# A change to a kernel

A Trainium2 kernel in raw Bass for eight cores. Each change is traced through the code before it is run; then its result is given, and at the end why.

## The inputs

From the reference program:

~~~python
D_MODEL = 1024
BATCH = 8
SEQ = 4096
DEPTH = 1
HEAD_DIM = 64
MIX_WIDTH = D_MODEL
ATTN_WIDTH = MIX_WIDTH // 2
SGU_WIDTH = MIX_WIDTH - ATTN_WIDTH
N_Q_HEADS = ATTN_WIDTH // HEAD_DIM
N_KV_HEADS = 2
Q_PER_KV = N_Q_HEADS // N_KV_HEADS
KV_WIDTH = N_KV_HEADS * HEAD_DIM
N_SGU_HEADS = 8
SGU_HEAD_DIM = SGU_WIDTH // N_SGU_HEADS
WINDOW = 128
BLOCK = 128
CHUNK = 128
NORM_EPS = 1e-5
NEG_INF = -1e30
SPLIT_SIZES = (ATTN_WIDTH, KV_WIDTH, KV_WIDTH, ATTN_WIDTH, SGU_WIDTH, SGU_WIDTH, SGU_WIDTH)
IN_WIDTH = sum(SPLIT_SIZES)
kernel_name = "hybrid_swa_sink_gmlp_parallel_heads"
def setup_inputs(seed: int = 0) -> dict:
    key = jax.random.key(seed)
    ks = jax.random.split(key, 12)
    f32 = jnp.float32
    x = jax.random.normal(ks[0], (BATCH, SEQ, D_MODEL), f32)
    norm_g = 1.0 + 0.02 * jax.random.normal(ks[1], (DEPTH, D_MODEL), f32)
    w_in = jax.random.normal(ks[2], (DEPTH, D_MODEL, IN_WIDTH), f32) * D_MODEL ** -0.5
    b_in = 0.02 * jax.random.normal(ks[3], (DEPTH, IN_WIDTH), f32)
    attn_sinks = 0.5 * jax.random.normal(ks[4], (DEPTH, N_Q_HEADS), f32)
    sgu_ln_g = 1.0 + 0.02 * jax.random.normal(ks[5], (DEPTH, SGU_WIDTH), f32)
    sgu_ln_b = 0.02 * jax.random.normal(ks[6], (DEPTH, SGU_WIDTH), f32)
    sgu_w = jax.random.normal(ks[7], (DEPTH, N_SGU_HEADS, CHUNK, CHUNK), f32) * CHUNK ** -0.5
    sgu_b = 1.0 + 0.02 * jax.random.normal(ks[8], (DEPTH, N_SGU_HEADS, CHUNK), f32)
    w_out = jax.random.normal(ks[9], (DEPTH, MIX_WIDTH, D_MODEL), f32) * MIX_WIDTH ** -0.5
    b_out = 0.02 * jax.random.normal(ks[10], (DEPTH, D_MODEL), f32)
    final_norm_g = 1.0 + 0.02 * jax.random.normal(ks[11], (D_MODEL,), f32)
    return {"x": x, "norm_g": norm_g, "w_in": w_in, "b_in": b_in,
            "attn_sinks": attn_sinks, "sgu_ln_g": sgu_ln_g, "sgu_ln_b": sgu_ln_b,
            "sgu_w": sgu_w, "sgu_b": sgu_b, "w_out": w_out, "b_out": b_out,
            "final_norm_g": final_norm_g}
~~~

## The kernel

This version passes the check below. Parts that the changes do not touch are left out, as marked.

~~~python
from contextlib import ExitStack
import itertools
import numpy as np
import ml_dtypes
import concourse.bass as bass
import concourse.mybir as mybir
from concourse.bass_utils import run_bass_kernel_spmd
F32 = mybir.dt.float32
BF16 = mybir.dt.bfloat16
AF = mybir.ActivationFunctionType
ALU = mybir.AluOpType
D = 1024
T = 4096
NCORES = 8
NT = T // 128
NS = T // 512
EPS = 1e-5
NCB = 22
CB_U, CB_VS, CB_ZS, CB_ZA, CB_Q, CB_K, CB_V = 0, 4, 8, 12, 16, 20, 21
# ... lines 20 to 26 left out
LAST_PARTS = (512, 384, 128)
def build_program():
# ... lines 29 to 45 left out
    def out_rows(n):
        return out_d[n * 128:(n + 1) * 128, :]
    with ExitStack() as es:
        def sb(name, shape, dt):
            return es.enter_context(nc.sbuf_tensor(name, list(shape), dt))
        def sem(name):
            return es.enter_context(nc.semaphore(name))
        w_all = sb("w_all", [128, NCB, 8, 128], BF16)
        w_out = sb("w_out_bf", [128, 8, D], BF16)
        xa = sb("xa", [128, 4, D], F32)
        xe = sb("xe", [128, 4, D], F32)
        xn = sb("xn", [128, 3, D], BF16)
# ... lines 58 to 66 left out
        PT = sb("PT", [128, 2, 1536], BF16)
        ET = sb("ET", [128, 2, 1536], BF16)
        LR = sb("LR", [128, 2, 512], F32)
# ... lines 70 to 76 stand in the diff
        WT = sb("WT_bf", [128, 8, 128], BF16)
        Cmat = sb("Cmat", [128, 4, 128], F32)
        pa = sb("pack_a_sb", [128, PA_W], F32)
        pb = sb("pack_b_sb", [128, PB_W], F32)
        bout = sb("bout_sb", [128, D], F32)
        gf = sb("gf_sb", [128, D], F32)
        nh = sb("neghalf", [128, 4], F32)
        eps_t = sb("eps_t", [128, 1], F32)
        dmy = sb("dmy", [128, 32], F32)
        st_ss = sb("st_ss", [128, 2, 4], F32)
        st_ms = sb("st_ms", [128, 2, 4], F32)
# ... lines 88 to 92 left out
        st_fs = sb("st_fs", [128, 4], F32)
        st_fm = sb("st_fm", [128, 4], F32)
        st_fr = sb("st_fr", [128, 4], F32)
# ... lines 96 to 98 left out
        ident = pa[:, PA_ID:PA_W].bitcast(BF16)
        sinks = pb[:, PB_SINK:PB_SINK + 4]
        lnb, lng = pb[:, PB_LNB:PB_LNB + 4], pb[:, PB_LNG:PB_LNG + 4]
# ... lines 102 to 107 stand in the diff
        s_sc, s_pv, s_et, s_ln, s_er = sem("s_sc"), sem("s_pv"), sem("s_et"), sem("s_ln"), sem("s_er")
        s_mk, s_fd, s_za, s_ma, s_ms = sem("s_mk"), sem("s_fd"), sem("s_za"), sem("s_ma"), sem("s_ms")
        s_uz, s_gv, s_bn, s_mv, s_ve, s_lr, s_vl = (sem(n) for n in ("s_uz", "s_gv", "s_bn", "s_mv", "s_ve", "s_lr", "s_vl"))
        s_sqx, s_msx, s_rsx, s_xna, s_xnd = (sem(n) for n in ("s_sqx", "s_msx", "s_rsx", "s_xna", "s_xnd"))
        s_bo, s_sqo, s_fm, s_fr, s_y, s_yd, s_yl = (sem(n) for n in ("s_bo", "s_sqo", "s_fm", "s_fr", "s_y", "s_yd", "s_yl"))
        s_wd, s_wp, s_init, s_zero, s_WT, s_es, s_cm = (sem(n) for n in ("s_wd", "s_wp", "s_init", "s_zero", "s_WT", "s_es", "s_cm"))
        s_gfm, s_root, s_end, s_lasty = sem("s_gfm"), sem("s_root"), sem("s_end"), sem("s_lasty")
        d_xa = [sem(f"d_xa{i}") for i in range(4)]
        d_xe = [sem(f"d_xe{i}") for i in range(4)]
        d_mx = [sem(f"d_mx{i}") for i in range(4)]
        d_xt = [sem(f"d_xt{i}") for i in range(4)]
        d_wo = [sem(f"d_wo{i}") for i in range(8)]
        d_pa, d_pb, d_bvs, d_wT, d_bsB, d_bout, d_gf = (sem(n) for n in ("d_pa", "d_pb", "d_bvs", "d_wT", "d_bsB", "d_bout", "d_gf"))
        d_o = [sem(f"d_o{i}") for i in range(4)]
        d_end, d_end0 = [sem(f"d_end{i}") for i in range(1, 5)], sem("d_end0")
        at, used = {}, [0] * 8
        def bank(b):
            return pp[:, b, :]
        def stage(cb):
            i = cb % 8
            return xe[:, i, :] if i < 4 else mix32[:, (i - 4) * D:(i - 3) * D]
        def landed(cb):
            i = cb % 8
            return (d_xe[i] if i < 4 else d_mx[i - 4]), 16 * (cb // 8 + 1)
        def converted(cb):
            if cb in POOL_W:
                return s_wp, POOL_W.index(cb) + 1
# ... lines 135 to 143 left out
        def tensor(e):
            issued = {"scores": 0, "products": 0}
            def banks_free(banks):
                for b in banks:
                    if used[b]:
                        e.wait_ge(done[b], used[b])
            def take(name, b):
                used[b] += 1
                at[name] = (b, used[b])
                if used[b] > 1:
                    e.wait_ge(done[b], used[b] - 1)
# ... lines 155 to 175 left out
            def need_xT(st, tt):
                if st < 2:
                    b, k = at["T", st, tt]
                    e.wait_ge(done[b], k)
# ... lines 180 to 278 left out
            def mix(st, jj, b):
                take((f"mix{jj}", st), b)
                if jj == 0:
                    e.wait_ge(s_vl, 4 * st + 4)
                for pc in range(4):
                    for hh in range(2):
                        i = e.matmul(bank(b)[hh * 64:(hh + 1) * 64, pc * 128:(pc + 1) * 128], lhsT=vln[:, pc, (2 * jj + hh) * 64:(2 * jj + hh + 1) * 64],
                                     rhs=WT[:, 2 * jj + hh, :], start=(pc == 0), stop=True, skip_group_check=True)
                i.then_inc(full[b], 1)
# ... lines 288 to 306 left out
            def half_out(n, hf, b):
                out(n, hf, b, 512 * hf, 512)
# ... lines 309 to 380 left out
            for st in range(1, NS - 1):
# ... lines 382 to 391 left out
                mix(st, 0, 7)
                if st > 1:
                    fm("q1", x1, CB_Q + 1, 6)
                    fm("q2", x1, CB_Q + 2, 0)
# ... lines 396 to 416 stand in the diff
                mix(st, 3, 7)
                half_out(o + 3, 1, 6)
                fm("u0", x1, CB_U, 0)
                fm("u1", x1, CB_U + 1, 1)
                vs(x1, 0, 7)
                fm("u2", x1, CB_U + 2, 2)
                vs(x1, 1, 3)
                fm("u3", x1, CB_U + 3, 6)
# ... lines 425 to 434 left out
            st, o = NS - 1, 4 * (NS - 2)
            n = 4 * st
            half_out(o, 0, 6)
            scores(n + 1)
            products(n)
# ... lines 440 to 461 stand in the diff
            out(n + 3, 0, 0, 0, 512)
            out(n + 3, 1, 7, 512, 384)
            out(n + 3, 2, 6, 896, 128)
        def scalar(e):
            warmed = itertools.count(1)
# ... lines 467 to 470 left out
            def into_junk(which):
                if squared["last"]:
                    e.wait_ge(s_sqx if squared["last"] == "x" else s_sqo, squared[squared["last"]])
                squared[which] += 1
                squared["last"] = which
            def square_x(st, tt):
                e.wait_ge(d_xa[tt], 16 * (st + 1))
                into_junk("x")
                e.activation(out=junk[:], in_=xa[:, tt, :], func=AF.Square, accum_out=st_ss[:, st % 2, tt:tt + 1]).then_inc(s_sqx, 1)
            def scale_x(tt):
                e.wait_ge(s_rsx, rsx_of(0, tt))
                if tt == 3:
                    b, k = at["T", 0, 0]
                    e.wait_ge(full[b], k)
                e.activation(out=xn[:, tt % 3, :], in_=xa[:, tt, :], func=AF.Copy, scale=st_rs[:, 0, tt:tt + 1]).then_inc(s_xna, 1)
            def copy_T(st, tt):
                b, k = at["T", st, tt]
                e.wait_ge(full[b], k)
                e.activation(out=wide(st, tt), in_=bank(b).bitcast(BF16).rearrange("p (c t) -> p c t", c=8), func=AF.Copy).then_inc(done[b], 1)
            def fm(name, st, cb, dst, func):
                b, k = at[name, st]
                e.wait_ge(full[b], k)
                e.activation(out=dst, in_=bank(b), func=func, bias=bias_fm[:, cb:cb + 1]).then_inc(done[b], 1)
# ... lines 494 to 498 left out
            def gelu_u(st, c):
                if st:
                    e.wait_ge(s_ms, 4 * (st - 1) + c + 1)
                fm(f"u{c}", st, CB_U + c, uT[:, c, :], AF.Gelu)
            def gelu_vs(st, tt):
                b, k = at[f"vs{tt}", st]
                e.wait_ge(done[b], k)
                vb = tt
                e.activation(out=vs_f[:, vb, :], in_=vs_f[:, vb, :], func=AF.Gelu).then_inc(s_gv, 1)
            def silu_zs(st, c):
                if st:
                    e.wait_ge(s_uz, 4 * (st - 1) + c + 1)
                fm(f"zs{c}", st, CB_ZS + c, zsT[:, c, :], AF.Silu)
            def silu_za(st, c):
                if st and c == 0:
                    e.wait_ge(s_za, 4 * st)
                fm(f"za{c}", st, CB_ZA + c, zaT[:, c, :], AF.Silu)
            def exp_s(n):
# ... lines 517 to 519 left out
                e.activation(out=ET[:, n % 2, :].rearrange("p (g b) -> p g b", g=2),
                             in_=pp[:, S_BANK:S_BANK + 4, :].rearrange("p (g a) b -> p g (a b)", g=2)[:, :, 0:768], func=AF.Exp,
                             scale=0.125).then_inc(s_et, 1)
            def inverse(n):
                lb = n % 2
                e.wait_ge(s_pv, n + 1)
                if n > 1:
                    e.wait_ge(s_ma, n - 1)
                for c in range(4):
                    i = e.activation(out=LR[:, lb, c * 128:(c + 1) * 128].rearrange("p (h q) -> p h q", h=2),
                                     in_=pp[:, V_BANK:V_BANK + 2, 256 + c * 64:256 + (c + 1) * 64], func=AF.Ln, bias=esink[:, c:c + 1])
                i.then_inc(s_ln, 1)
                e.wait_ge(s_ln, n + 1)
                e.activation(out=LR[:, lb, :], in_=LR[:, lb, :], func=AF.Exp, scale=-1.0).then_inc(s_er, 1)
            def square_o(n, buf):
                for hf in range(2):
                    b, k = at[f"o{hf}", n]
                    e.wait_ge(done[b], k)
                into_junk("o")
                e.activation(out=junk[:], in_=buf[:, n % 4, :], func=AF.Square, accum_out=st_fs[:, n % 4:n % 4 + 1]).then_inc(s_sqo, 1)
# ... lines 540 to 587 left out
            square_x(2, 0)
            square_x(2, 1)
            inverse(2)
            square_x(2, 2)
            square_x(2, 3)
            inverse(3)
# ... lines 594 to 600 left out
            gelu_u(1, 3)
            gelu_vs(1, 3)
            warm(AF.Silu)
# ... lines 604 to 617 stand in the diff
                    q(x1, 1)
                exp_s(n + 1)
                inverse(n)
# ... lines 621 to 648 stand in the diff
                gelu_u(x1, 3)
# ... lines 650 to 691 stand in the diff
            for i, (c0, width) in enumerate(((0, 512), (512, 384))):
                b, k = at[f"o{i}", LAST]
# ... lines 694 to 707 stand in the diff
                e.wait_ge(s, v)
                e.tensor_tensor(out=w_all[:, cb, :, :], in0=stage(cb).rearrange("p (k c) -> p k c", k=8),
                                in1=gcol.unsqueeze(2).to_broadcast([128, 8, 128]), op=ALU.mult).then_inc(s_wd, 1)
            def scale_x(st, tt):
                e.wait_ge(s_rsx, rsx_of(st, tt))
                if st:
                    ot, ow = (st, 0) if tt == 3 else (st - 1, tt or 3)
                    if ot > 1:
                        e.wait_ge(d_xt[ow], 16 * (ot - 1))
                    else:
                        b, k = at["T", ot, ow]
                        e.wait_ge(full[b], k)
                e.tensor_scalar(out=xn[:, tt % 3, :], in0=xa[:, tt, :], scalar1=st_rs[:, st % 2, tt:tt + 1], scalar2=None,
                                op0=ALU.mult).then_inc(s_xnd, 1)
            def copy_T(st, tt):
                b, k = at["T", st, tt]
                e.wait_ge(full[b], k)
                e.tensor_copy(out=wide(st, tt), in_=bank(b).bitcast(BF16).rearrange("p (c t) -> p c t", c=8)).then_inc(done[b], 1)
            def q(st, c):
                b, k = at[f"q{c}", st]
                e.wait_ge(full[b], k)
                e.tensor_scalar(out=qT[:, st % 2, c, :], in0=bank(b), scalar1=bias_fm[:, CB_Q + c:CB_Q + c + 1], scalar2=None,
                                op0=ALU.add).then_inc(done[b], 1)
            def v(st):
# ... lines 732 to 734 left out
                e.tensor_tensor(out=v_r[:, ks:ks + 4, :], in0=bank(b).rearrange("p (a c) -> p a c", a=4),
                                in1=bv_bc.unsqueeze(1).to_broadcast([128, 4, 128]), op=ALU.add).then_inc(done[b], 1)
            def vs_bias(st, tt):
# ... lines 738 to 741 left out
                e.tensor_tensor(out=vs_f[:, tt, :], in0=bank(b), in1=bvs[:], op=ALU.add).then_inc(done[b], 1)
# ... lines 743 to 750 left out
            def vs_norm(st, tt):
# ... lines 752 to 756 left out
                e.tensor_scalar(out=vln[:, tt, :], in0=vs_f[:, t % 4, :], scalar1=st_mv[:, t % 4, 0:1], scalar2=st_lr[:, t % 4:t % 4 + 1],
                                op0=ALU.subtract, op1=ALU.mult).then_inc(s_vl, 1)
            def gate(st, c):
                b, k = at[f"u{c}", st]
                e.wait_ge(done[b], k)
                b, k = at[f"zs{c}", st]
                e.wait_ge(done[b], k)
                e.tensor_tensor(out=uT[:, c, :], in0=uT[:, c, :], in1=zsT[:, c, :], op=ALU.mult).then_inc(s_uz, 1)
            def mixed(st, jj):
                b, k = at[f"mix{jj}", st]
                t = 4 * st + jj
                e.wait_ge(full[b], k)
                if t > 1:
                    e.wait_ge(s_ms, t - 1)
                e.scalar_tensor_tensor(out=sgt[:, jj % 2, :].rearrange("p (c t) -> p c t", c=4), in0=bank(b).rearrange("p (c t) -> p c t", c=4),
                                       scalar=lng[:, jj:jj + 1], in1=Cmat[:, jj, :].unsqueeze(1).to_broadcast([128, 4, 128]),
                                       op0=ALU.mult, op1=ALU.add).then_inc(done[b], 1)
            def mask(n):
                e.wait_ge(s_et, n + 1)
                if n > 1:
                    e.wait_ge(s_pv, n - 1)
                to, of = (t[:, n % 2, :].rearrange("p (i c q) -> p i c q", i=6, c=4) for t in (PT, ET))
                m = mask6.rearrange("p (i q) -> p i q", i=6).unsqueeze(2).to_broadcast([128, 6, 4, 64])
                e.tensor_tensor(out=to, in0=of, in1=m, op=ALU.mult).then_inc(s_mk, 1)
            def fold(n):
                e.wait_ge(s_mk, n + 1)
                for rows, where in ((slice(64, 128), BLK_X), (slice(0, 64), BLK_Y)):
                    to, z = (t[rows, n % 2, :].rearrange("p (i q) -> p i q", i=6) for t in (ET, PT))
                    pick, rest = (slice(w[0], w[1] + 1, w[1] - w[0]) for w in (where, BLK_Z))
                    e.tensor_tensor(out=to[:, pick], in0=z[:, pick], in1=z[:, rest], op=ALU.add).then_inc(s_fd, 1)
            def gated(n):
                st, j, lb = n // 4, n % 4, n % 2
                e.wait_ge(s_za, n + 1)
                if st > 1 and j == 0:
                    b, k = at["o1", 4 * (st - 2) + 3]
                    e.wait_ge(full[b], k)
                e.tensor_tensor(out=mixT[:, st % 2, 0:4, j * 128:(j + 1) * 128].rearrange("p c (h q) -> p h c q", h=2),
                                in0=pp[:, V_BANK:V_BANK + 2, 0:256].rearrange("p h (c q) -> p h c q", c=4),
                                in1=LR[:, lb, :].rearrange("p (c h q) -> p h c q", c=4, h=2), op=ALU.mult).then_inc(s_ma, 1)
            def residual(n, hf, buf, c0, width):
                b, k = at[f"o{hf}", n]
                if hf == 0:
                    e.wait_ge(s_bo, n + 1)
                e.wait_ge(full[b], k)
                e.tensor_tensor(out=buf[:, n % 4, c0:c0 + width], in0=bank(b)[:, 0:width], in1=buf[:, n % 4, c0:c0 + width],
                                op=ALU.add).then_inc(done[b], 1)
            def halves(n, hf):
                residual(n, hf, xe if n < NT - 4 else xa, 512 * hf, 512)
            def with_bias(n):
                if n < NT - 4:
                    e.wait_ge(d_xe[n % 4], 48 + 16 * (n // 4 + 1))
                    if n == 0:
                        e.wait_ge(d_bout, 16)
                    e.tensor_tensor(out=xe[:, n % 4, :], in0=xe[:, n % 4, :], in1=bout[:], op=ALU.add).then_inc(s_bo, 1)
                else:
                    e.wait_ge(s_xnd, 3 + n - 4)
                    e.tensor_tensor(out=xa[:, n % 4, :], in0=xa[:, n % 4, :], in1=bout[:], op=ALU.add).then_inc(s_bo, 1)
            def normed(n):
                if n == 0:
                    e.wait_ge(d_gf, 16)
# ... lines 817 to 822 stand in the diff
                        b, k = at[f"za{c}", 0]
                        e.wait_ge(done[b], k)
                e.wait_ge(s_er, n + 1)
                e.tensor_tensor(out=LR[:, n % 2, :].rearrange("p (c q) -> p c q", c=4), in0=LR[:, n % 2, :].rearrange("p (c q) -> p c q", c=4),
                                in1=zaT[:, :, n * 128:(n + 1) * 128], op=ALU.mult).then_inc(s_za, 1)
            def WT_bf():
                e.wait_ge(d_wT, 16)
                e.wait_ge(d_pb, 16)
                e.tensor_tensor(out=WT[:], in0=stage_wT, in1=mask_c.unsqueeze(1).to_broadcast([128, 8, 128]), op=ALU.mult).then_inc(s_WT, 1)
            def Cmat_of():
                b, k = at["cmat"]
                e.wait_ge(d_bsB, 16)
                e.wait_ge(full[b], k)
                for jj in range(4):
                    i = e.scalar_tensor_tensor(out=Cmat[:, jj, :], in0=bank(b)[:, jj * 128:(jj + 1) * 128], scalar=lnb[:, jj:jj + 1],
                                               in1=Cmat[:, jj, :], op0=ALU.mult, op1=ALU.add)
                i.then_inc(done[b], 1)
# ... lines 840 to 930 left out
            scale_x(2, 3)
# ... lines 932 to 940 left out
            with_bias(0)
            with_bias(1)
            for st in range(1, NS - 1):
                n, o, x1 = 4 * st, 4 * (st - 1), st + 1
                more = st + 2 < NS
                q(x1, 0)
# ... lines 947 to 985 stand in the diff
                vs_aggr(x1, 0)
                vs_bias(x1, 1)
                normed(o + 3)
# ... lines 989 to 1002 stand in the diff
                vs_aggr(x1, 3)
                with_bias(n)
# ... lines 1005 to 1007 left out
                with_bias(n + 1)
                gate(x1, 2)
# ... lines 1010 to 1077 stand in the diff
                                   op0=ALU.mult, op1=ALU.mult).then_inc(s_yd, 1)
        def gpsimd(e):
            def convert(cb):
                s, v = landed(cb)
                e.wait_ge(s, v)
                e.tensor_tensor(out=w_all[:, cb, :, :], in0=stage(cb).rearrange("p (k c) -> p k c", k=8),
                                in1=gcol.unsqueeze(2).to_broadcast([128, 8, 128]), op=ALU.mult).then_inc(s_wp, 1)
            def rstd_x(st, a, b):
                e.wait_ge(s_sqx, 4 * st + b)
                par, k = st % 2, rsx_of(st, a)
                e.tensor_scalar(out=st_ms[:, par, a:b], in0=st_ss[:, par, a:b], scalar1=1.0 / D, scalar2=EPS, op0=ALU.mult,
                                op1=ALU.add).then_inc(s_msx, 1)
                e.wait_ge(s_msx, k)
                e.tensor_tensor(out=st_rs[:, par, a:b], in0=st_ms[:, par, a:b], in1=nh[:, 0:b - a], op=ALU.pow).then_inc(s_rsx, 1)
            def rstd_vs(st, tt):
# ... lines 1093 to 1095 left out
                e.tensor_scalar(out=st_ve[:, v:v + 1], in0=st_mv[:, v, 1:2], scalar1=1.0, scalar2=EPS, op0=ALU.mult,
                                op1=ALU.add).then_inc(s_ve, 1)
                e.wait_ge(s_ve, t + 1)
                e.tensor_tensor(out=st_lr[:, v:v + 1], in0=st_ve[:, v:v + 1], in1=nh[:, 0:1], op=ALU.pow).then_inc(s_lr, 1)
            def rstd_o(n):
                s = n % 4
                e.wait_ge(s_sqo, n + 1)
                e.tensor_scalar(out=st_fm[:, s:s + 1], in0=st_fs[:, s:s + 1], scalar1=1.0 / D, scalar2=EPS, op0=ALU.mult,
                                op1=ALU.add).then_inc(s_fm, 1)
                e.wait_ge(s_fm, n + 1)
                e.tensor_tensor(out=st_fr[:, s:s + 1], in0=st_fm[:, s:s + 1], in1=nh[:, 0:1], op=ALU.pow).then_inc(s_fr, 1)
            def sgu(st, jj):
                b, k = at[f"mix{jj}", st]
                if st > 1 and jj == 0:
                    ob, ok = at["o1", 4 * (st - 2) + 3]
                    e.wait_ge(full[ob], ok)
                e.wait_ge(s_uz, 4 * st + jj + 1)
                e.wait_ge(done[b], k)
                e.tensor_tensor(out=mixT[:, st % 2, 4 + jj, :], in0=sgt[:, jj % 2, :], in1=uT[:, jj, :], op=ALU.mult).then_inc(s_ms, 1)
            def gates(n):
                st, j, lb = n // 4, n % 4, n % 2
                if j == 0:
                    for c in range(4):
                        b, k = at[f"za{c}", st]
                        e.wait_ge(done[b], k)
                e.wait_ge(s_er, n + 1)
                e.tensor_tensor(out=LR[:, lb, :].rearrange("p (c q) -> p c q", c=4), in0=LR[:, lb, :].rearrange("p (c q) -> p c q", c=4),
                                in1=zaT[:, :, j * 128:(j + 1) * 128], op=ALU.mult).then_inc(s_za, 1)
# ... lines 1124 to 1157 left out
            sgu(0, 0)
            sgu(0, 1)
            rstd_x(2, 0, 4)
            sgu(0, 2)
            sgu(0, 3)
            rstd_vs(1, 0)
            rstd_vs(1, 1)
            rstd_vs(1, 2)
# ... lines 1166 to 1183 stand in the diff
                rstd_vs(x1, 1)
                rstd_vs(x1, 2)
# ... lines 1186 to 1219 stand in the diff
                    s, v = (s_xnd, tt + 1) if st == 1 and tt < 2 else (s_xna, tt - 1) if st == 1 else (s_xnd, 3 + 4 * (st - 2) + tt)
                    e.wait_ge(s, v)
                e.dma_start(out=xa[:, tt, :], in_=x_rows(4 * st + tt)).then_inc(d_xa[tt], 16)
            def load_w(cb):
                if cb >= 8:
                    s, v = converted(cb - 8)
                    e.wait_ge(s, v)
                e.dma_start(out=stage(cb), in_=win_d[cb]).then_inc(landed(cb)[0], 16)
            def load_xe(n):
# ... lines 1229 to 1234 left out
                e.dma_start(out=xe[:, s, :], in_=x_rows(n)).then_inc(d_xe[s], 16)
            def turn(st, tt):
                if tt == 0:
                    b, k = at["v" if st == 2 else "za3", st - 2]
                    e.wait_ge(full[b], k)
                e.wait_ge(s_xnd, 3 + 4 * (st - 1) + tt)
                e.dma_start_transpose(out=wide(st, tt), in_=xn[:, tt % 3, :]).then_inc(d_xt[tt], 16)
            def store(n):
                e.wait_ge(s_y, n + 1)
                e.dma_start(out=out_rows(n), in_=xe[:, n % 4, :]).then_inc(d_o[n % 4], 16)
            for tt in range(4):
                load_x(0, tt)
            for cb in range(NCB):
# ... lines 1248 to 1250 left out
                if cb in X1_BEHIND:
                    load_x(1, X1_BEHIND.index(cb))
                if cb == 14:
# ... lines 1254 to 1257 left out
            e.dma_start(out=bout[:], in_=bout_d).then_inc(d_bout, 16)
# ... lines 1259 to 1261 left out
            e.dma_start(out=gf[:], in_=gf_d).then_inc(d_gf, 16)
            for tt in range(4):
                load_x(2, tt)
            load_xe(2)
            load_xe(3)
            for tt in range(4):
                turn(2, tt)
# ... lines 1269 to 1303 stand in the diff
                e.wait_ge(d_o[s], 16 * (NS - 1))
                e.wait_ge(d_end[s], 16)
            e.wait_ge(d_end0, 16)
# ... lines 1307 to 1313 left out
def _host_layout(inp):
# ... lines 1315 to 1318 left out
    cols = np.concatenate([np.arange(1280, 2816), 768 + hp, hp, np.arange(512, 768)])
    w_p = w_in[:, cols].reshape(8, 128, NCB, 128).transpose(2, 1, 0, 3).reshape(NCB, 128, D)
# ... lines 1321 to 1358 left out
~~~

## The check

Each version is built for the chip and then run in the instruction-level simulator with its race detector on. The run must end, and the outputs must be finite and agree with the reference within bounds. A version can fail by a data race, a semaphore race, a deadlock, NaN or inf, wrong values, a read of memory that it has not written, or a refusal by the build. The simulator fills memory that was never written with NaN and refuses most reads of bytes that still belong to an earlier tile.

## Change 1, to the kernel above

~~~diff
--- before.py
+++ after.py
@@ -70,7 +70,6 @@
         mixT = sb("mixT", [128, 2, 8, 512], BF16)
         sgt = sb("sgt", [128, 2, 512], F32)
         junk = sb("junk", [128, D], BF16)
-        last_y = sb("last_y", [128, LAST_PARTS[-1]], F32)
         ones64 = sb("ones64", [128, 64], BF16)
         esink = sb("esink", [128, 4], F32)
         bvs = sb("bvs_sb", [128, 512], F32)
@@ -102,6 +101,7 @@
         bv_bc = pb[:, PB_BV:PB_BV + 128]
         mask6, mask_c = pb[:, PB_MK:PB_MC].bitcast(BF16), pb[:, PB_MC:PB_W].bitcast(BF16)
         mix32 = mixT[:].bitcast(F32).rearrange("p a b c -> p (a b c)")
+        last_x, last_y = sgt[:, 0, :], sgt[:, 1, 0:LAST_PARTS[-1]]
         stage_wT = LR[:].rearrange("p a (h t) -> p (a h) t", t=128)
         full = [sem(f"full{b}") for b in range(8)]
         done = [sem(f"done{b}") for b in range(8)]
@@ -396,21 +396,21 @@
                 if st == 1:
                     for k in range(8):
                         e.wait_ge(d_wo[k], 16)
-                half_out(o, 0, 0 if st == 1 else 7)
+                half_out(o, 0, 1)
                 half_out(o, 1, 6)
                 scores(n + 2)
                 products(n + 1)
                 mix(st, 1, 7)
                 fm("q3", x1, CB_Q + 3, 6)
                 fm("k", x1, CB_K, 0)
-                half_out(o + 1, 0, 7)
+                half_out(o + 1, 0, 1)
                 half_out(o + 1, 1, 6)
                 scores(n + 3)
                 products(n + 2)
                 mix(st, 2, 7)
                 values(x1, 6)
                 half_out(o + 2, 0, 0)
-                half_out(o + 2, 1, 7)
+                half_out(o + 2, 1, 1)
                 half_out(o + 3, 0, 6)
                 scores(n + 4)
                 products(n + 3)
@@ -440,22 +440,22 @@
             mix(st, 0, 7)
             half_out(o, 1, 6)
             half_out(o + 1, 0, 0)
+            mix(st, 1, 7)
             half_out(o + 1, 1, 6)
             scores(n + 2)
             products(n + 1)
-            mix(st, 1, 7)
+            mix(st, 2, 7)
             half_out(o + 2, 0, 6)
-            mix(st, 2, 0)
-            half_out(o + 2, 1, 7)
+            half_out(o + 2, 1, 0)
+            mix(st, 3, 7)
             half_out(o + 3, 0, 6)
             scores(n + 3)
             products(n + 2)
-            mix(st, 3, 7)
-            half_out(o + 3, 1, 6)
+            half_out(o + 3, 1, 7)
             half_out(n, 0, 0)
-            half_out(n, 1, 7)
-            half_out(n + 1, 0, 6)
+            half_out(n, 1, 6)
             products(n + 3)
+            half_out(n + 1, 0, 7)
             half_out(n + 1, 1, 1)
             half_out(n + 2, 0, 2)
             half_out(n + 2, 1, 3)
@@ -604,14 +604,18 @@
             silu_zs(1, 0)
             silu_zs(1, 1)
             silu_zs(1, 2)
+            square_x(3, 0)
             silu_zs(1, 3)
+            square_x(3, 1)
             silu_za(1, 0)
             silu_za(1, 1)
+            square_x(3, 2)
             silu_za(1, 2)
             silu_za(1, 3)
+            square_x(3, 3)
             for st in range(1, NS - 1):
                 n, o, x1 = 4 * st, 4 * (st - 1), st + 1
-                more = st + 2 < NS
+                more = st + 3 < NS
                 warm(AF.Exp)
                 if st == 1:
                     exp_s(n)
@@ -621,28 +625,21 @@
                 if st > 1:
                     q(x1, 1)
                 q(x1, 2)
-                if more:
-                    square_x(st + 2, 0)
-                    square_x(st + 2, 1)
                 exp_s(n + 2)
                 inverse(n + 1)
                 q(x1, 3)
                 square_o(o, xe)
                 k(x1)
-                if more:
-                    square_x(st + 2, 2)
                 exp_s(n + 3)
                 inverse(n + 2)
-                if more:
-                    square_x(st + 2, 3)
                 square_o(o + 1, xe)
                 exp_s(n + 4)
                 inverse(n + 3)
+                square_o(o + 2, xe)
                 warm(AF.Gelu)
-                square_o(o + 2, xe)
                 gelu_u(x1, 0)
+                square_o(o + 3, xe)
                 gelu_u(x1, 1)
-                square_o(o + 3, xe)
                 gelu_vs(x1, 0)
                 gelu_u(x1, 2)
                 gelu_vs(x1, 1)
@@ -650,42 +647,45 @@
                 gelu_vs(x1, 2)
                 gelu_vs(x1, 3)
                 warm(AF.Silu)
-                for c in range(4):
-                    silu_zs(x1, c)
-                for c in range(4):
-                    silu_za(x1, c)
+                silu_zs(x1, 0)
+                silu_zs(x1, 1)
+                if more:
+                    square_x(st + 3, 0)
+                silu_zs(x1, 2)
+                if more:
+                    square_x(st + 3, 1)
+                silu_zs(x1, 3)
+                if more:
+                    square_x(st + 3, 2)
+                silu_za(x1, 0)
+                silu_za(x1, 1)
+                if more:
+                    square_x(st + 3, 3)
+                silu_za(x1, 2)
+                silu_za(x1, 3)
             st, o = NS - 1, 4 * (NS - 2)
             n = 4 * st
             warm(AF.Exp)
             exp_s(n + 1)
             inverse(n)
+            square_o(o, xe)
             exp_s(n + 2)
             inverse(n + 1)
-            square_o(o, xe)
             square_o(o + 1, xe)
             exp_s(n + 3)
             inverse(n + 2)
             square_o(o + 2, xe)
             square_o(o + 3, xe)
+            inverse(n + 3)
             square_o(n, xa)
-            inverse(n + 3)
             tail_scalar(e, square_o)
-        def root(e, s, sq, bias, count):
+        def root(e, s, sq, bias):
             e.activation(out=st_fr[:, s:s + 1], in_=sq, func=AF.Ln, scale=1.0 / D, bias=bias).then_inc(s_root, 1)
-            e.wait_ge(s_root, 2 * count - 1)
+            e.wait_ge(s_root, 1)
             e.activation(out=st_fr[:, s:s + 1], in_=st_fr[:, s:s + 1], func=AF.Exp, scale=-0.5).then_inc(s_root, 1)
-        def scaled(n):
-            cb = CB_U + 2 * (NT - 1 - n)
-            return w_all[:, cb:cb + 2, :, :].rearrange("p a k c -> p (a k c)").bitcast(F32)
         LAST = NT - 1
         def tail_scalar(e, square_o):
-            e.wait_ge(s_sqo, NT - 3)
-            root(e, 0, st_fs[:, 0:1], eps_t[:, 0:1], 1)
             square_o(NT - 3, xa)
-            e.wait_ge(s_sqo, NT - 2)
-            root(e, 1, st_fs[:, 1:2], eps_t[:, 0:1], 2)
-            e.wait_ge(s_gfm, 1)
-            e.activation(out=scaled(NT - 4), in_=scaled(NT - 4), func=AF.Copy, scale=st_fr[:, 0:1]).then_inc(s_yl, 1)
             square_o(NT - 2, xa)
             par = LAST % 2
             e.wait_ge(s_sqo, NT - 1)
@@ -694,14 +694,17 @@
                 e.wait_ge(done[b], k)
                 e.activation(out=junk[:, c0:c0 + width], in_=xa[:, 3, c0:c0 + width], func=AF.Square,
                              accum_out=st_ms[:, par, i:i + 1]).then_inc(s_sqo, 1)
+            e.wait_ge(s_gfm, 1)
+            e.wait_ge(s_fr, NT - 2)
+            e.activation(out=xa[:, 1, :], in_=xa[:, 1, :], func=AF.Copy, scale=st_fr[:, 1:2]).then_inc(s_yl, 1)
             e.wait_ge(s_sqo, NT + 1)
-            e.wait_ge(s_end, 3)
-            root(e, 3, st_ms[:, par, 1:2], st_fm[:, 3:4], 3)
-            e.wait_ge(s_gfm, 4)
-            e.wait_ge(s_root, 6)
-            e.activation(out=scaled(LAST)[:, 0:512], in_=scaled(LAST)[:, 0:512], func=AF.Copy, scale=st_fr[:, 3:4]).then_inc(s_yl, 1)
+            e.wait_ge(s_end, 2)
+            root(e, 3, st_ms[:, par, 1:2], st_fm[:, 3:4])
+            e.wait_ge(s_gfm, 2)
+            e.wait_ge(s_root, 2)
+            e.activation(out=last_x, in_=last_x, func=AF.Copy, scale=st_fr[:, 3:4]).then_inc(s_yl, 1)
             e.wait_ge(s_yl, 2)
-            e.dma_start(out=out_rows(LAST)[:, 0:512], in_=scaled(LAST)[:, 0:512]).then_inc(d_end0, 16)
+            e.dma_start(out=out_rows(LAST)[:, 0:512], in_=last_x).then_inc(d_end0, 16)
         def vector(e):
             def convert(cb):
                 s, v = landed(cb)
@@ -817,6 +820,10 @@
                 e.wait_ge(s_fr, n + 1)
                 e.scalar_tensor_tensor(out=xe[:, n % 4, :], in0=xe[:, n % 4, :], scalar=st_fr[:, n % 4:n % 4 + 1], in1=gf[:],
                                        op0=ALU.mult, op1=ALU.mult).then_inc(s_y, 1)
+            def normed_last(n):
+                e.wait_ge(s_fr, n + 1)
+                e.scalar_tensor_tensor(out=xa[:, n % 4, :], in0=xa[:, n % 4, :], scalar=st_fr[:, n % 4:n % 4 + 1], in1=gf[:],
+                                       op0=ALU.mult, op1=ALU.mult).then_inc(s_yd, 1)
             def gates(n):
                 if n == 0:
                     for c in range(4):
@@ -947,39 +954,52 @@
                 if st == 1:
                     mask(n)
                     fold(n)
-                mixed(st, 0)
                 mask(n + 1)
                 fold(n + 1)
+                mixed(st, 0)
+                if more:
+                    scale_x(st + 2, 0)
+                else:
+                    with_bias(n + 4)
                 gated(n)
                 halves(o, 0)
+                if more:
+                    scale_x(st + 2, 1)
+                else:
+                    with_bias(n + 4 + 1)
                 halves(o, 1)
-                mixed(st, 1)
-                mask(n + 2)
-                fold(n + 2)
                 if st == 1:
                     with_bias(2)
                     with_bias(3)
+                mask(n + 2)
+                fold(n + 2)
+                mixed(st, 1)
+                if more:
+                    scale_x(st + 2, 2)
+                else:
+                    with_bias(n + 4 + 2)
+                gated(n + 1)
                 halves(o + 1, 0)
-                gated(n + 1)
+                if more:
+                    scale_x(st + 2, 3)
+                else:
+                    with_bias(n + 4 + 3)
                 halves(o + 1, 1)
-                mixed(st, 2)
                 mask(n + 3)
                 fold(n + 3)
+                mixed(st, 2)
                 v(x1)
-                normed(o)
                 gated(n + 2)
                 halves(o + 2, 0)
                 halves(o + 2, 1)
                 halves(o + 3, 0)
-                mixed(st, 3)
+                normed(o)
                 mask(n + 4)
                 fold(n + 4)
+                mixed(st, 3)
                 halves(o + 3, 1)
                 normed(o + 1)
                 gated(n + 3)
-                if more:
-                    scale_x(st + 2, 0)
-                    scale_x(st + 2, 1)
                 vs_bias(x1, 0)
                 normed(o + 2)
                 vs_stats(x1, 0)
@@ -989,14 +1009,10 @@
                 vs_norm(x1, 0)
                 vs_stats(x1, 1)
                 vs_aggr(x1, 1)
-                if more:
-                    scale_x(st + 2, 2)
                 vs_bias(x1, 2)
                 vs_norm(x1, 1)
                 vs_stats(x1, 2)
                 vs_aggr(x1, 2)
-                if more:
-                    scale_x(st + 2, 3)
                 vs_bias(x1, 3)
                 vs_norm(x1, 2)
                 vs_stats(x1, 3)
@@ -1010,68 +1026,60 @@
                 with_bias(n + 2)
                 gate(x1, 3)
                 with_bias(n + 3)
-                if st == NS - 2:
-                    for m in range(4):
-                        with_bias(n + 4 + m)
             st, o = NS - 1, 4 * (NS - 2)
             n = 4 * st
             halves(o, 0)
+            mask(n + 1)
+            fold(n + 1)
             mixed(st, 0)
-            mask(n + 1)
             halves(o, 1)
-            fold(n + 1)
+            gated(n)
             halves(o + 1, 0)
-            gated(n)
+            mixed(st, 1)
             halves(o + 1, 1)
-            mixed(st, 1)
             mask(n + 2)
+            fold(n + 2)
+            gated(n + 1)
             mixed(st, 2)
             halves(o + 2, 0)
-            fold(n + 2)
+            normed(o)
             halves(o + 2, 1)
-            gated(n + 1)
+            mixed(st, 3)
             halves(o + 3, 0)
-            mixed(st, 3)
             mask(n + 3)
             fold(n + 3)
+            normed(o + 1)
+            gated(n + 2)
             halves(o + 3, 1)
-            normed(o)
             halves(n, 0)
-            gated(n + 2)
+            normed(o + 2)
             halves(n, 1)
-            normed(o + 1)
             halves(n + 1, 0)
-            normed(o + 2)
+            normed(o + 3)
             halves(n + 1, 1)
-            normed(o + 3)
             gated(n + 3)
             halves(n + 2, 0)
+            normed_last(n)
             halves(n + 2, 1)
-            e.wait_ge(s_gfm, 2)
-            e.wait_ge(s_root, 4)
-            e.tensor_scalar(out=scaled(n + 1), in0=scaled(n + 1), scalar1=st_fr[:, 1:2], scalar2=None, op0=ALU.mult).then_inc(s_yd, 1)
             residual(n + 3, 0, xa, 0, 512)
-            e.wait_ge(s_sqo, NT - 1)
-            e.tensor_scalar(out=st_fm[:, 2:3], in0=st_fs[:, 2:3], scalar1=1.0 / D, scalar2=EPS, op0=ALU.mult, op1=ALU.add).then_inc(s_end, 1)
             residual(n + 3, 1, xa, 512, 384)
-            e.wait_ge(s_sqo, NT)
             par = LAST % 2
-            e.tensor_scalar(out=st_fm[:, 3:4], in0=st_ms[:, par, 0:1], scalar1=1.0 / D, scalar2=EPS, op0=ALU.mult, op1=ALU.add).then_inc(s_end, 1)
             b, k = at["o2", LAST]
             width = LAST_PARTS[2]
             e.wait_ge(full[b], k)
-            e.tensor_tensor(out=last_y[:], in0=bank(b)[:, 0:width], in1=xa[:, 3, D - width:], op=ALU.add).then_inc(s_lasty, 1)
+            e.wait_ge(s_ms, NT)
+            e.tensor_tensor(out=last_y, in0=bank(b)[:, 0:width], in1=xa[:, 3, D - width:], op=ALU.add).then_inc(s_lasty, 1)
             e.tensor_tensor(out=bank(b)[:, 0:width], in0=bank(b)[:, 0:width], in1=xa[:, 3, D - width:], op=ALU.add).then_inc(s_lasty, 1)
             e.wait_ge(s_lasty, 2)
-            e.scalar_tensor_tensor(out=bank(b)[:, width:2 * width], in0=bank(b)[:, 0:width], scalar=1.0 / D, in1=last_y[:], op0=ALU.mult,
+            e.scalar_tensor_tensor(out=bank(b)[:, width:2 * width], in0=bank(b)[:, 0:width], scalar=1.0 / D, in1=last_y, op0=ALU.mult,
                                    op1=ALU.mult, accum_out=st_ms[:, par, 2:3]).then_inc(s_lasty, 1)
-            e.wait_ge(s_end, 2)
+            e.wait_ge(s_sqo, NT + 1)
+            e.tensor_scalar(out=st_fm[:, 3:4], in0=st_ms[:, par, 0:1], scalar1=1.0 / D, scalar2=EPS, op0=ALU.mult, op1=ALU.add).then_inc(s_end, 1)
+            e.wait_ge(s_end, 1)
             e.wait_ge(s_lasty, 3)
             e.tensor_tensor(out=st_fm[:, 3:4], in0=st_fm[:, 3:4], in1=st_ms[:, par, 2:3], op=ALU.add).then_inc(s_end, 1)
-            e.wait_ge(s_gfm, 3)
-            e.wait_ge(s_fr, NT - 3)
-            e.tensor_scalar(out=scaled(n + 2), in0=scaled(n + 2), scalar1=st_fr[:, 2:3], scalar2=None, op0=ALU.mult).then_inc(s_yd, 1)
-            e.wait_ge(s_root, 6)
+            normed_last(n + 2)
+            e.wait_ge(s_root, 2)
             e.scalar_tensor_tensor(out=xa[:, 3, 512:D - width], in0=xa[:, 3, 512:D - width], scalar=st_fr[:, 3:4], in1=gf[:, 512:D - width],
                                    op0=ALU.mult, op1=ALU.mult).then_inc(s_yd, 1)
             e.scalar_tensor_tensor(out=xa[:, 3, D - width:], in0=bank(b)[:, 0:width], scalar=st_fr[:, 3:4], in1=gf[:, D - width:],
@@ -1166,18 +1174,18 @@
             rstd_vs(1, 3)
             for st in range(1, NS - 1):
                 n, o, x1 = 4 * st, 4 * (st - 1), st + 1
-                sgu(st, 0)
-                gates(n)
-                sgu(st, 1)
-                gates(n + 1)
-                rstd_o(o)
-                sgu(st, 2)
-                gates(n + 2)
-                rstd_o(o + 1)
-                sgu(st, 3)
                 if st + 2 < NS:
                     rstd_x(st + 2, 0, 4)
+                gates(n)
+                sgu(st, 0)
+                gates(n + 1)
+                sgu(st, 1)
+                rstd_o(o)
+                gates(n + 2)
+                sgu(st, 2)
+                rstd_o(o + 1)
                 gates(n + 3)
+                sgu(st, 3)
                 rstd_o(o + 2)
                 rstd_o(o + 3)
                 rstd_vs(x1, 0)
@@ -1186,34 +1194,26 @@
                 rstd_vs(x1, 3)
             st, o = NS - 1, 4 * (NS - 2)
             n = 4 * st
+            gates(n)
             sgu(st, 0)
-            gates(n)
             sgu(st, 1)
             gates(n + 1)
+            rstd_o(o)
             sgu(st, 2)
-            rstd_o(o)
             sgu(st, 3)
             rstd_o(o + 1)
             gates(n + 2)
             rstd_o(o + 2)
             rstd_o(o + 3)
-            def times_gf(m, hf):
-                b, k = at[f"o{hf}", m]
-                cols = slice(hf * 512, (hf + 1) * 512)
-                e.wait_ge(done[b], k)
-                i = e.tensor_tensor(out=scaled(m)[:, cols], in0=xa[:, m % 4, cols], in1=gf[:, cols], op=ALU.mult)
-                if hf or m == LAST:
-                    i.then_inc(s_gfm, 1)
-            times_gf(n, 0)
-            times_gf(n, 1)
-            times_gf(n + 1, 0)
             gates(n + 3)
-            times_gf(n + 1, 1)
-            times_gf(n + 2, 0)
-            times_gf(n + 2, 1)
-            e.wait_ge(s_end, 1)
-            e.tensor_tensor(out=st_fr[:, 2:3], in0=st_fm[:, 2:3], in1=nh[:, 0:1], op=ALU.pow).then_inc(s_fr, 1)
-            times_gf(LAST, 0)
+            rstd_o(n)
+            rstd_o(n + 1)
+            e.tensor_tensor(out=xa[:, 1, :], in0=xa[:, 1, :], in1=gf[:], op=ALU.mult).then_inc(s_gfm, 1)
+            b, k = at["o0", LAST]
+            e.wait_ge(done[b], k)
+            e.wait_ge(s_ms, NT)
+            e.tensor_tensor(out=last_x, in0=xa[:, 3, 0:512], in1=gf[:, 0:512], op=ALU.mult).then_inc(s_gfm, 1)
+            rstd_o(n + 2)
         def sync(e):
             def load_x(st, tt):
                 if st:
@@ -1269,35 +1269,30 @@
                 load_x(3, tt)
             for st in range(1, NS - 1):
                 n, o = 4 * st, 4 * (st - 1)
+                if st + 2 < NS:
+                    for tt in range(4):
+                        turn(st + 2, tt)
+                        if st + 3 < NS:
+                            load_x(st + 3, tt)
                 store(o)
                 store(o + 1)
                 load_xe(n)
-                if st + 2 < NS:
-                    turn(st + 2, 0)
-                    turn(st + 2, 1)
                 store(o + 2)
                 load_xe(n + 1)
-                if st + 2 < NS:
-                    turn(st + 2, 2)
                 store(o + 3)
-                if st + 2 < NS:
-                    turn(st + 2, 3)
                 load_xe(n + 2)
                 load_xe(n + 3)
-                if st + 3 < NS:
-                    for tt in range(4):
-                        load_x(st + 3, tt)
             o, n = 4 * (NS - 2), 4 * (NS - 1)
             store(o)
             store(o + 1)
             store(o + 2)
             store(o + 3)
+            e.wait_ge(s_yd, 1)
+            e.dma_start(out=out_rows(n), in_=xa[:, 0, :]).then_inc(d_end[0], 16)
             e.wait_ge(s_yl, 1)
-            e.dma_start(out=out_rows(n), in_=scaled(n)).then_inc(d_end[0], 16)
-            e.wait_ge(s_yd, 1)
-            e.dma_start(out=out_rows(n + 1), in_=scaled(n + 1)).then_inc(d_end[1], 16)
+            e.dma_start(out=out_rows(n + 1), in_=xa[:, 1, :]).then_inc(d_end[1], 16)
             e.wait_ge(s_yd, 2)
-            e.dma_start(out=out_rows(n + 2), in_=scaled(n + 2)).then_inc(d_end[2], 16)
+            e.dma_start(out=out_rows(n + 2), in_=xa[:, 2, :]).then_inc(d_end[2], 16)
             e.wait_ge(s_yd, 4)
             e.dma_start(out=out_rows(LAST)[:, 512:], in_=xa[:, 3, 512:]).then_inc(d_end[3], 16)
             for s in range(4):
~~~

### Trace

1. The hunks, in order.
 - `last_y` loses its own buffer. `last_x, last_y` become views of `sgt` slots 0 and 1.
 - Tensor queue: `half_out` in the loop moves to bank 1, and the last super-tile is reordered over banks 0, 6, 7.
 - Scalar: `square_x(st + 2)` becomes `square_x(st + 3)`, moved to the Silu part, with `square_x(3, ·)` before the loop; `square_o` calls move.
 - Scalar tail: `scaled` and two `root` calls go; `s_root`, `s_end`, `s_gfm` are recounted.
 - Vector: `normed_last` is added. In the loop, `scale_x(st + 2, ·)` moves to the front, with an `else` branch of `with_bias(n + 4 + m)`. The old `with_bias(n + 4 + m)` block after `with_bias(n + 3)` goes.
 - Vector tail: reordered, with new counts on `s_end` and `s_ms`.
 - Pool: `rstd_x` moves first, `gates` goes before `sgu`, `rstd_o(n..n+2)` replaces `times_gf`.
 - Sync: `turn` and `load_x` go to the front of the loop; the final stores read `xa`.

2. Views of `sgt`. Slot 0 holds 512 floats and `last_x` needs 512; slot 1 gives `last_y` 128. Does any reader of `sgt` remain? `sgu(7, 2)` and `sgu(7, 3)` read them, and they are increments 31 and 32 of `s_ms`. Both new writers wait `e.wait_ge(s_ms, NT)` with NT = 32. The slots are free.

3. Bank 1 in the tensor queue. `half_out(o, 0, 1)` goes through `take`, which waits `done[1]` for the previous user. The order against `exp_s` reading scores lies in lines 155 to 175 or in `out`, both left out. Bank 0 was already taken between scores in the same way, by `q2` and `k`. The deciding lines are not printed, so no fault is established here.

4. `square_x(st + 3)`. For st = 1 the tile is 4, parity 0. Has `rstd_x(2)` read parity 0 of `st_ss`? `square_x(4, 0)` waits `d_xa[0]` at 80, and `load_x(4, 0)` waits `s_xnd >= 3 + 8 = 11`, which is `scale_x(3, 0)`. That scale waits for `rstd_x(3)`, which follows `rstd_x(2)` and its `s_msx` wait. Closed. For `square_x(3, ·)`, `load_x(3)` waits on `scale_x(2)`, past `rstd_x(1)`. In the last trips, st = 4 squares tile 7, and st = 5 and 6 square nothing, as `more` says.

5. Front of the loop. Can it hang? For st = 1, `rstd_x(3, 0, 4)` needs `s_sqx >= 16`, given by the four squares before the loop. `scale_x(3, 0)` waits `d_xt[3] >= 16`, from `turn(2, 3)`. `scale_x(3, 3)` waits `d_xt[0] >= 32`, from `turn(3, 0)`, which needs `s_xnd >= 11`, given by `scale_x(3, 0)`. Sync now issues that turn before `store(o)`, so no printed cycle appears. In st = 5, tile 7 is scaled and turned, with `s_xnd` values 27 to 30.

6. Pool against vector. `gates(n)` waits `s_er`, then `sgu(st, 0)` waits for `mixed(st, 0)`. Vector runs `mixed(st, 0)` before `gated(n)`, and `mixed(st, 2)` waits `s_ms >= 4 * st + 1`, which is `sgu(st, 0)`. The chain moves forward.

7. The `with_bias` counts. `s_bo` is one counter, and `residual` waits `e.wait_ge(s_bo, n + 1)`. That is right only if biases run in the order of n.
 - Before the loop: 0 and 1, count 2.
 - st = 1: 2 and 3, then 4 to 7, count 8.
 - st = 3 ends with 12 to 15, count 16.
 - st = 5 ends with 20 to 23, count 24.
 - st = 6, n = 24: `more` is false, so `with_bias(28)` comes first and makes the count 25; 29, 30, 31 make it 28. Only later do `with_bias(24)` to `with_bias(27)` make it 29 to 32.
 The old code ran 28 to 31 after 24 to 27, in step with the waits.

8. Does the shift matter? In st = 6, `halves(20..23)` wait 21 to 24, still correct. After the loop comes `halves(24, 0)`, waiting `s_bo >= 25`, a value reached by `with_bias(28)`. The bias that wrote `xe[:, 0, :]`, tile 24, is the 29th increment. The wait no longer covers the write that `residual(24, 0)` reads and overwrites in place.

9. Does another line order them? The remaining wait is `e.wait_ge(full[b], k)`, from the matmul of `out(24, 0)`. That chain needs `mixT`, weights and bank frees; no printed tensor-queue wait names `s_bo`. Between the two on vector stand `with_bias(25)`, `gate(7, 2)`, `with_bias(26)`, `gate(7, 3)`, `with_bias(27)`, and left-out lines 1005 to 1007 and 1010. The printed gates wait on `done` of the u and zs banks, which scalar gives without needing tile 24's bias. `with_bias(27)` waits only for its load.

10. Is the queue's order enough? Both ends are vector instructions, and the vector queue issues in order. The Trainium skill's page "VectorE: DVE Perf Modes" says that the drain between two vector operations does not make a read after a write safe, and that the semaphore does. One intervening operation removed the stale value in its measurement, which would make stale data unlikely on silicon here. It gives no ordering that the detector can see, and this kernel waits on itself for such pairs, as `fold` does with `s_mk` and the tail with `s_lasty`. The suspicion stands: write of `xe[:, 0, :]` and read of it have no semaphore between them. Tiles 25, 26, 27 wait 26, 27, 28 and have the same gap.

11. Tail counts. `s_fr` reaches 29, 30, 31 by `rstd_o(28..30)`, and `normed_last(28)`, the scalar copy and `normed_last(30)` wait 29, 30, 31. `s_root` ends at 2 and is waited at 2. `s_end` goes 1, 2. `s_gfm` goes 1 for `xa[:, 1, :]` and 2 for `last_x`. `s_yd` goes 1 to 4, matching sync. Pool multiplies `xa[:, 1, :]` after `rstd_o(29)` waited `s_sqo >= 30`, so the square has read it. All operands there are SBUF. These close.

12. Weighing. No deadlock or refusal follows from printed lines. The reordering of `with_bias(28..31)` ahead of `with_bias(24..27)` leaves `residual(24..27)` waiting on increments of other tiles, and for tile 24 nothing printed replaces that wait, on every schedule. The values would probably still come out right in program order, so the expected report is an unordered write and read of `xe` on the vector engine: a data race.

Verdict before the run: it fails with a data race (chance of passing: 13 in 100).

### Result

The version failed with a data race.

~~~text
RaceCondition: Single-core race (core 0)
READ(xe) without proper synchronization with prior op WRITE(xe) which is DVE instruction #476, but this READ is only synchronized with DVE instructions through #475.
Prior Instruction I-6453 : DVE TensorTensor out=[dt.float32@xe_set:[[4096, 128], [1, 1024]]] in=[dt.float32@xe_set:[[4096, 128], [1, 1024]], dt.float32@bout_sb_set:[[1024, 128], [1, 1024]]] op=AluOpType.add  update:S[s_bo]++1
Current Instruction I-6476 : DVE TensorTensor out=[dt.float32@xe_set:[[4096, 128], [1, 512]]] in=[dt.float32@pp_set+3072:[[4096, 128], [1, 512]], dt.float32@xe_set:[[4096, 128], [1, 512]]] op=AluOpType.add  update:S[done6]++1
~~~

## Trying a fix

Steps 7 to 9 found this fault: I-6453 is `with_bias(24)`, increment 29 of `s_bo`, and I-6476 is `residual(24, 0)` from bank 6 (offset 3072), which waits for 25. Tiles 24 to 27 must wait for 29 to 32.

~~~diff
--- before.py
+++ after.py
@@ -800,5 +800,5 @@
                 b, k = at[f"o{hf}", n]
                 if hf == 0:
-                    e.wait_ge(s_bo, n + 1)
+                    e.wait_ge(s_bo, n + 5 if NT - 8 <= n < NT - 4 else n + 1)
                 e.wait_ge(full[b], k)
                 e.tensor_tensor(out=buf[:, n % 4, c0:c0 + width], in0=bank(b)[:, 0:width], in1=buf[:, n % 4, c0:c0 + width],
~~~

Each of tiles 24 to 27 now waits for its own bias. Tiles 28 to 31 have increments 25 to 28 and keep the later waits 29 to 32. All 32 increments precede these residuals on the vector queue, so no wait can hang. The early biases stay where the change put them. The remaining risk is a second fault in the rewritten tail, hidden so far; its printed counts close, though some bank waits are left out. Chance of passing: 84 in 100.

The patched version passed the check.

The pass bears out that the wait for 29 orders `residual(24, 0)` after its bias; the patched version was not run on a chip. It cures the fault and gives up no part of the change. "Tiles 24 to 27 must wait for 29 to 32" is too strong: only tile 24 lacked cover, since `fold(29)`'s wait on `s_mk` covers the biases of 25 to 27 before `halves(25, 0)`.

## Why change 1 failed

The rule comes from the code and the message: `s_bo` counts increments, not tiles, so `e.wait_ge(s_bo, n + 1)` is right only if the biases run in order of n. Before the change, 28 to 31 ran after 24 to 27, which kept count and tile in step.

A chip would likely not be harmed (not run). The Trainium skill's VectorE page says the drain does not make a same-engine read after a write safe, but one intervening operation removed the stale data; here several intervene.

The trace in hindsight. The forecast was right. Steps 7 and 8 decided it, by counting `s_bo`. Step 9 is false where it says "left-out lines 1005 to 1007 and 1010": only 1005 to 1007 are left out there, since 1010 begins the part that stands in the diff. Step 9 could not see whether those left-out lines order the pair; the message shows that nothing does. Step 3 rested on left-out lines about bank 1; the patched version leaves those bank lines unchanged, so its pass settles that doubt for the simulator. The last sentence of step 10 is false about the gap. Tiles 25 to 27 have the same shifted counts, but before `halves(25, 0)` stands `fold(29)`, which waits on `s_mk` for `mask(29)`, and vector issues `mask(29)` after `with_bias(27)`. The message counts cover as a prefix of the vector queue ("through #475"), so that wait covers their writes; only `halves(24, 0)` comes before it. Step 1 is loose about the banks: three of the loop's eight `half_out` calls move to bank 1.

To carry over. When producers that share one counting semaphore are reordered, recount which producer makes each awaited value. A wait for n + 1 covers tile n only if tile n's increment is among the first n + 1, also on a single VectorE queue.
